# A change to a kernel

A Trainium2 kernel in raw Bass. Each change is traced through the code before it is run; then its result is given, and at the end why.

## The inputs

From the reference program:

~~~python
D_MODEL = 1024
BATCH = 1
SEQ = 256
DEPTH = 1
HEAD_DIM = 64
FOX_HEADS = 8
DIFF_HEADS = 4
FOX_WIDTH = FOX_HEADS * HEAD_DIM
DIFF_WIDTH = DIFF_HEADS * 2 * HEAD_DIM
MIX_WIDTH = FOX_WIDTH + DIFF_WIDTH
IN_WIDTH = 3 * FOX_WIDTH + FOX_HEADS + 3 * DIFF_WIDTH
D_FF = ((8 * D_MODEL // 3 + 255) // 256) * 256
BLOCK_Q = 128
EPS = 1e-6
PLE_DIM = 256
SGU_CHUNK = 128
SGU_GROUPS = 8
SGU_WIDTH = D_MODEL
SGU_GROUP_DIM = SGU_WIDTH // SGU_GROUPS
ATT_HEADS = 16
ATT_WIDTH = ATT_HEADS * HEAD_DIM
MOBA_BLOCK = 256
MOBA_TOPK = 3
Q_CHUNK = 64
REL_BUCKETS = 32
REL_MAX_DIST = 1024
D_FF_2 = 4 * D_MODEL
SPLITS = (SGU_WIDTH, SGU_WIDTH, ATT_WIDTH, ATT_WIDTH, ATT_WIDTH, D_MODEL, D_MODEL)
IN_COLS = sum(SPLITS)
_gather_blocks = jax.vmap(jax.vmap(lambda blocks, idx: blocks[idx]))
_drawn_inputs = setup_inputs
def setup_inputs(seed=0):
    out = dict(first_inputs(seed))
    for name, value in second_inputs(seed + 1).items():
        if name != "x":
            out[name + "_2"] = value
    return out
def setup_inputs(seed=0):
    import zlib
    import numpy as np
    out = dict(_drawn_inputs(seed))
    spreads = {}
    factors = {'ln1_g': 8.0,
     'ln2_g': 8.0,
     'b_f': 8.0,
     'fox_qk_g': 8.0,
     'diff_qk_g': 8.0,
     'diff_lam': 3.128,
     'diff_norm_g': 25.732,
     'ln_v_g_2': 41.912,
     'ln_v_b_2': 64.0,
     'norm_ple_g_2': 200.0,
     'norm_mix_g_2': 8.0,
     'b_sgu_spatial_2': 8.0,
     'rel_bias_2': 27.093,
     'norm_ffn_g_2': 8.0,
     'p_2': 8.0,
     'w_ple_gate_2': 8.0,
     'w_ple_proj_2': 8.0}
    for name, (base, spread) in spreads.items():
        noise = np.random.default_rng([zlib.crc32(name.encode()), seed]).standard_normal(out[name].shape)
        drawn = base * np.exp(spread * noise) if base else spread * noise
        out[name] = __import__('jax').numpy.asarray(drawn.astype(out[name].dtype))
    for name, factor in factors.items():
        out[name] = (out[name] * factor).astype(out[name].dtype)
    return out
~~~

## The kernel

This version passes the check below. Parts that the changes do not touch are left out, as marked.

~~~python
from contextlib import ExitStack
from math import exp as _exp
import numpy as np
import concourse.bass as bass
from concourse import mybir
F32 = mybir.dt.float32
F32R = mybir.dt.float32r
ALU = mybir.AluOpType
ACT = mybir.ActivationFunctionType
AX = mybir.AxisListType.X
P = 128
D = 1024
S = 256
TB = S // P
KC = D // P
HD = 64
FOX, DIFF, MOBA = 8, 4, 16
GATE = HD + FOX
W = 512
DFF = 2816
DFF2 = 4096
EPS = 1e-6
MASKED = -1e30
BUCKETS = 32
LAM_INIT = 0.8 - 0.6 * _exp(0.0)
SKEW = 384
RAW, SPL = 5, 3
C_ID, C_MASK, C_ALIBI, C_HOT = 0, 128, 384, 1408
C_ALL = C_HOT + SKEW
V_LN1, V_B1, V_LN2, V_MIX, V_FFN, V_PLE, V_BS, V_QK, V_DN = 0, 8, 24, 32, 40, 48, 56, 64, 68
V_ALL = 69
V_EARLY = V_LN2
V_C = V_ALL + 3
PAIRS = FOX // 2 + DIFF + MOBA // 2
FOX_P, DIFF_P = FOX // 2, DIFF
BETWEEN = {"fox": (2, 1, 2, 1, 2), 1: (2, 1, 2, 1, 1), 2: (3, 1, 1, 0, 1), 3: (2, 0, 2, 0, 1),
           "diff": (2, 0, 1, 0, 1), 7: (1, 0, 1, 0, 2),
           "moba": (2, 0, 1, 0, 1), 8: (2, 0, 1, 0, 0), 15: (2, 1, 1, 1, 1)}
def kind_of(u):
    return "fox" if u < FOX_P else "diff" if u < FOX_P + DIFF_P else "moba"
def plan():
    tiles, slabs, order = [], [], []
    def tile(name, n, chunks, operand, width=W):
        tiles.append(dict(name=name, n=n, K=chunks, operand=operand, width=width))
        return len(tiles) - 1
    def slab(T, weight, col, k0, chunks=4, width=W):
        s = len(slabs)
        slabs.append(dict(weight=weight, row=k0 * P, chunks=chunks, col=col, cols=width))
        return [("piece", dict(T=T, k=k0 + j, slab=s, off=j * width, first=j == 0, last=j == chunks - 1))
                for j in range(chunks)]
    def whole(name, n, weight, col, operand, width=W):
        T = tile(name, n, KC, operand, width)
        return slab(T, weight, col, 0, 4, width) + slab(T, weight, col, 4, 4, width) + [("evac", T)]
    def long(name, n, weight, operand, chunks):
        T = tile(name, n, chunks, operand)
        out = []
        for k0 in range(0, chunks, 4):
            out += slab(T, weight, n * W, k0, min(4, chunks - k0))
        return out + [("evac", T)]
    def halves(name, weight, col, operand, ahead, between, after=()):
        Ts = [tile(name, n, KC, operand) for n in range(2)]
        out = slab(Ts[0], weight, col, 0) + ahead + slab(Ts[1], weight, col + W, 0) + between
        for n, T in enumerate(Ts):
            out += slab(T, weight, col + n * W, 4) + [("evac", T)] + (after[n] if after else [])
        return out
    def insert(items, *at):
        out = list(items)
        for pos, steps in sorted(at, reverse=True, key=lambda x: x[0]):
            out[pos:pos] = steps
        return out
    def attention(us, filler, late=()):
        filler = list(filler)
        def fill(n):
            out = []
            while n > 0 and filler:
                it = filler.pop(0)
                out.append(it)
                n -= it[0] in ("piece", "ada")
            while filler and filler[0][0] not in ("piece", "ada"):
                out.append(filler.pop(0))
            return out
# ... lines 82 to 100 left out
    def turns(kind, n, pairs):
        return [("turn", (kind, n, h)) for h in pairs]
    def parts(kind, n, pairs):
        return [("part", (kind, n, h)) for h in pairs]
    ada = [("ada", j) for j in range(3 * KC)]
    fox = [tile("fox", n, KC, "h") for n in range(2)]
    def column(j):
        return [("col", j), ("part0", j)]
    def rows(j):
        return [("chunk", j), ("rows", j)]
# ... lines 111 to 113 left out
    for j in range(KC):
        slabs.append(dict(weight="w_in", row=j * P, chunks=1, col=0, cols=2 * W))
        pair = [("piece", dict(T=fox[n], k=j, slab=j, off=n * W, first=n == 0, last=n == 1)) for n in range(2)]
        if j < KC - 2:
# ... lines 118 to 133 left out
    tail += insert(fill, *[(j, [ada[10 + j]]) for j in range(8)])
    order += [("scores", 0), ("heads", 1), ("lam", 0)] + tail[:3]
    tail = tail[3:]
    order += attention(list(range(FOX_P + DIFF_P)), tail, ada[18:20] + [("grow", 0)])
    order += [("diffnorm", 0)] + ada[20:21] + turns("diff", 0, (0, 1)) + ada[21:22]
    order += slab(wo[0], "w_out", 0, 4) + [("evac", wo[0])]
    order += insert(slab(wo[1], "w_out", W, 4), (1, [("sums", (1, 0))])) + [("evac", wo[1]), ("sums", (1, 1))] + ada[22:24]
    order += [("mod", 2), ("norm", 1)]
    order += turns("norm", 1, (0, 1)) + parts("norm", 1, (0, 1)) + turns("norm", 1, (2, 3)) + parts("norm", 1, (2, 3))
    late = []
# ... lines 144 to 170 left out
    most = slab(wo[0], "w_out_2", 0, 0) + slab(wo[1], "w_out_2", W, 0)
    order += attention(list(range(FOX_P + DIFF_P, PAIRS)), gates, most[:3])
    order += [("merge", 1)] + most[3:6] + turns("merge", 1, (0, 1)) + most[6:]
    order += slab(wo[0], "w_out_2", 0, 4) + [("evac", wo[0])]
    order += insert(slab(wo[1], "w_out_2", W, 4), (2, [("sums", (3, 0)), *turns("norm", 3, (0, 1))]))
    order += [("evac", wo[1]), ("sums", (3, 1)), ("norm", 3)]
    order += halves("ff1", "w_ff1_2", 0, "h", turns("norm", 3, (2, 3)), [])
    turns2 = [turns("hid2", n, (0, 1)) for n in range(DFF2 // W)]
    for n in range(2, DFF2 // W):
        now = whole("ff1", n, "w_ff1_2", n * W, "h")
        order += insert(now, (4, turns2[n - 1] if n > 2 else turns2[0] + turns2[1]))
    order += insert(long("ff2", 0, "w_ff2_2", "hid", DFF2 // P), (4, turns2[-1]), (10, [("pT", 0)]))
    order += insert(long("ff2", 1, "w_ff2_2", "hid", DFF2 // P), (6, [("sums", (4, 0)), *turns("norm", 4, (0, 1))]))
    for n in (0, 1):
        order += long("ple_proj", n, "w_ple_proj_2", "p", 2) + [[("sums", (4, 1)), ("norm", 4)], []][n]
# ... lines 186 to 206 left out
TILES, SLABS, ORDER, TURNS = plan()
assert [p["slab"] for kind, p in ORDER if kind == "piece" and p["first"]] == list(range(len(SLABS)))
LAST_SLAB = {p["T"]: p["slab"] for kind, p in ORDER if kind == "piece"}
STREAM = [it for it in ORDER if it[0] in ("split", "ada", "chunk")]
STREAM_AT = {it: n for n, it in enumerate(STREAM)}
def transfers(it):
    return 2 if it[0] == "chunk" else 1
def spread(ap, n):
    return bass.AP(tensor=ap.tensor, offset=ap.offset, ap=[list(d) for d in ap.ap] + [[0, n]])
def backwards(ap):
    d = [list(x) for x in ap.ap]
    step, n = d[-1]
    return bass.AP(tensor=ap.tensor, offset=ap.offset + step * (n - 1), ap=d[:-1] + [[-step, n]])
def twice(ap):
    d = [list(d) for d in ap.ap]
    return bass.AP(tensor=ap.tensor, offset=ap.offset, ap=[d[0], [0, TB], d[1]])
def slabs_before(step, operand):
    n = 0
    for it in ORDER:
        if it == step:
            return n
        if it[0] == "piece" and it[1]["last"] and TILES[it[1]["T"]]["operand"] == operand:
            n = it[1]["slab"] + 1
    raise ValueError(step)
def turned_head(u, i):
    k = kind_of(u)
    if k == "fox":
        return 2 * u + i
    if k == "diff":
        return FOX + u - FOX_P
    return FOX + DIFF + 2 * (u - FOX_P - DIFF_P) + i
def pair_of_turned(j):
    if j < FOX:
        return j // 2
    if j < FOX + DIFF:
        return FOX_P + j - FOX
    return FOX_P + DIFF_P + (j - FOX - DIFF) // 2
def build(nc, A, out):
    ctx = ExitStack()
    with ctx:
        def sem(name):
            return ctx.enter_context(nc.semaphore(name))
        def sb(name, shape, dt=F32, where=None):
            return (where or ctx).enter_context(nc.sbuf_tensor(name, shape, dt))
        PS = ctx.enter_context(nc.psum_tensor("PS", [P, 8, W], F32))
        skew = nc.dram_tensor("skew_dram", [MOBA, SKEW], F32, kind="Internal")
        raw = sb("raw", [P, RAW, 4 * W])
        whi = sb("whi", [P, SPL, 4 * W], F32R)
        wlo = sb("wlo", [P, SPL, 4 * W], F32R)
        hT = sb("hT", [P, 2, KC, S], F32R)
        qT = sb("qT", [P, 2, 2, S], F32R)
        gk = ExitStack()
        kT = sb("kT", [P, 2, 2, S], F32R, gk)
        gk.close()
        pin = sb("pin", [P, TB, W])[:, :, 0:2 * P]
        x = sb("x", [P, TB, D])
        con = sb("con", [P, C_ALIBI])
        identr = sb("identr", [P, P], F32R)
        col = sb("col", [P, V_C + KC])
        cond32 = sb("cond32", [P, KC, 32])
        sel = sb("sel", [P, 1])
        lam = sb("lam", [P, 6])
        expo = sb("expo", [P, 16])
        mod = sb("mod", [P, 3, W])
        nmax = sb("nmax", [P, 2 * PAIRS, TB])
        lsum = sb("lsum", [P, 2 * PAIRS, TB])
        rinv = sb("rinv", [P, 2 * PAIRS, TB])
        nss = sb("nss", [P, 6, TB, 2])
        nrs = sb("nrs", [P, 6, TB])
        nrs2 = sb("nrs2", [P, 6, TB])
        ident = con[:, C_ID:C_ID + P]
        mask = con[:, C_MASK:C_MASK + 2 * P]
        g = ExitStack()
        tok1 = sb("tok1", [P, 6, TB, W], F32, g)
        sq = sb("sq", [P, TB, W], F32, g)
        gg = ExitStack()
        aff1 = sb("aff1", [P, 2, S], F32, gg)
        gg.close()
        mixT = sb("mixT", [P, 2, KC, S], F32R, g)
        alibi = sb("alibi", [P, DIFF, 2 * P], F32, g)
        AB = sb("AB", [P, 4, KC], F32, g)
        wfg = tok1[:, 5].rearrange("p t w -> p (t w)")[:, 0:KC * GATE].rearrange("p (k h) -> p k h", k=KC)
        wfgs = sb("wfgs", [P, 2, KC, GATE], F32R, g)
        bf = sb("bf", [GATE, 1], F32, g)
        fgt = sb("fgt", [GATE, 4, S], F32, g)
        ones = sb("ones", [GATE, S], F32, g)
        valT = sb("valT", [P, S], F32, g)
        cumq = sb("cumq", [P, TB, FOX], F32, g)
        ncum = sb("ncum", [P, 2, S], F32R, g)
        hss = sb("hss", [P, 4, TB * 8], F32, g)
        hrs = sb("hrs", [P, 4, TB * 8], F32, g)
        dss = sb("dss", [P, TB * DIFF], F32, g)
        drs = sb("drs", [P, TB * DIFF], F32, g)
        od = tok1[:, 1]
        g1row = tok1[:, 0].rearrange("p t w -> p (t w)")
        gg = ExitStack()
        vec = sb("vec", [V_ALL, P], F32, gg)
        crow = sb("crow", [KC, P], F32, gg)
        lamb = sb("lamb", [P, 4, HD], F32, gg)
        lprod = sb("lprod", [P, 2, HD], F32, gg)
        cond = sb("cond", [P, 2, KC], F32, gg)
        hot = sb("hot", [BUCKETS + 1, SKEW], F32, gg)
        table = sb("table", [BUCKETS + 1, MOBA], F32, gg)
        relrow = sb("relrow", [MOBA, SKEW], F32, gg)
        gg.close()
        gg = ExitStack()
        _ = sb("setup_space", [P, 1472], F32, gg)
        xn1 = sb("xn1", [P, TB, D], F32, gg)
        gg.close()
        gg = ExitStack()
        _ = sb("relrow_space", [P, 1024], F32, gg)
        sc1 = sb("sc1", [P, 2, 2, 3 * P], F32, gg)
        pt1 = sb("pt1", [P, 2, 3 * P], F32, gg)
        mcum = sb("mcum", [P, 2, 3 * P], F32, gg)
        gg.close()
        g.close()
        g = ExitStack()
        hidT1 = sb("hidT1", [P, 2, DFF // P, S], F32R, g)
        hid1 = sb("hid1", [P, 2, TB, W], F32, g)
        th1 = sb("th1", [P, TB, W], F32, g)
        xnb = sb("xnb", [P, TB, D], F32, g)
        affb = sb("affb", [P, 4, S], F32, g)
        g2row = sb("g2row", [P, D], F32, g)
        tmpb = affb[:, :, :].rearrange("p c s -> p (c s)").rearrange("p (t w) -> p t w", t=TB)
        g.close()
        g = ExitStack()
        tok2 = sb("tok2", [P, 3, TB, D], F32, g)
        ub = sb("ub", [P, TB, D], F32, g)
        vb = sb("vb", [P, TB, D], F32, g)
        toep = sb("toep", [P, MOBA, 2 * P], F32, g)
        sc2 = sb("sc2", [P, 2, 2, 3 * P], F32, g)
        pt2 = sb("pt2", [P, 2, 3 * P], F32, g)
        wsT = sb("wsT", [P, 8, P], F32, g)
        ws = sb("ws", [P, 8, P], F32, g)
        th2 = ws[:, :, :].rearrange("p g s -> p (g s)").rearrange("p (t w) -> p t w", t=TB)
        ybT = wsT[:, 0:2, :].rearrange("p g s -> p (g s)")
        bn = sb("bn", [P, TB, 2, 6], F32, g)
        mv = sb("mv", [P, TB, 2], F32, g)
        vrs = sb("vrs", [P, TB], F32, g)
        lngb = toep[:, 0:8, :].rearrange("p h k -> p (h k)").rearrange("p (a d) -> p a d", a=2)
        g.close()
        g = ExitStack()
        hid2 = sb("hid2", [P, 2, TB, W], F32, g)
        gg = ExitStack()
        hidT2 = sb("hidT2", [P, 2, DFF2 // P, S], F32R, gg)
        gg.close()
        pp = sb("pp", [P, TB, D], F32, g)
        gfin = sb("gfin", [P, D], F32, g)
        fin = sb("fin", [P, TB, D], F32, g)
        thp = sb("thp", [P, 2, TB, W], F32, g)
        pT = qT[:, :]
        g.close()
        raw_in = [sem(f"raw_in{i}") for i in range(RAW)]
        hi_made = sem("hi_made")
        lo_made = sem("lo_made")
        rows_done = sem("rows_done")
        ada_used = sem("ada_used")
        gemm_done = sem("gemm_done")
        cond_in = sem("cond_in")
        early_in = sem("early_in")
        early_ps = sem("early_ps")
        early_col = sem("early_col")
        first_done = sem("first_done")
        vec_in = sem("vec_in")
        x_in = sem("x_in")
        setup_in = sem("setup_in")
        late_bias_in = sem("late_bias_in")
        rows_ps = sem("rows_ps")
        row_in = sem("row_in")
        col_ps = sem("col_ps")
        sel_made = sem("sel_made")
        ab0_made = sem("ab0_made")
        aff_made = sem("aff_made")
        part_hi = sem("part_hi")
        part_lo = sem("part_lo")
        sums0_made = sem("sums0_made")
        gate_w_in = sem("gate_w_in")
        alibi_in = sem("alibi_in")
        c_ps = sem("c_ps")
        c_col = sem("c_col")
        vec_ps = sem("vec_ps")
        col_made = sem("col_made")
        cond_th = sem("cond_th")
        cond_made = sem("cond_made")
        zeroed = sem("zeroed")
        rel_ps = sem("rel_ps")
        rel_row = sem("rel_row")
        rel_out = sem("rel_out")
        rel_in = sem("rel_in")
        table_set = sem("table_set")
        lam_dot = sem("lam_dot")
        lam_exp = sem("lam_exp")
        lam_made = sem("lam_made")
        mod_in = sem("mod_in")
        mod_T = sem("mod_T")
        ab_made = sem("ab_made")
        g_ps = sem("g_ps")
# ... lines 404 to 429 left out
        heads_hi = sem("heads_hi")
# ... lines 431 to 437 left out
        probs_ps = sem("probs_ps")
        probs_sb = sem("probs_sb")
# ... lines 440 to 487 left out
        def slab_view(t, slot, s):
            m = SLABS[s]
            return t[:, slot, 0:m["chunks"] * m["cols"]]
        def home(s):
            return (s // 2 % SPL, s % 2) if s < KC else ((s - KC // 2) % SPL, 0)
        def split_view(t, s):
            slot, half = home(s)
            return t[:, slot, half * 2 * W:half * 2 * W + SLABS[s]["chunks"] * SLABS[s]["cols"]]
        def slabs_under(s):
            slot, half = home(s)
            under = [e for e in range(s) if home(e)[0] == slot and (e >= KC or s >= KC or home(e)[1] == half)]
            return under[-1] + 1 if under else 0
        def landed(eng, it):
            n = STREAM_AT[it]
            eng.wait_ge(raw_in[n % RAW], 16 * sum(transfers(STREAM[m]) for m in range(n % RAW, n + 1, RAW)))
            return n % RAW
        def bank0(T):
            return 2 * (T % 2)
        def tile_ps(T):
            return PS[:, bank0(T):bank0(T) + TB, 0:TILES[T]["width"]]
        def complete(eng, T):
            if T == 0:
                eng.wait_ge(first_done, 1)
            else:
                eng.wait_ge(gemm_done, LAST_SLAB[T] + 1)
        def by_rows(T):
            return TILES[T]["name"] in ("w_out", "ple") and TILES[T]["n"] == 1
        def rows_complete(eng, T, t):
            if by_rows(T) and t == 0:
                eng.wait_ge(rows_done, 1 if TILES[T]["name"] == "w_out" else 2)
            else:
                complete(eng, T)
# ... lines 520 to 533 left out
        def turn_bank(q):
            return 4 + (q % 4 if q >= 2 else q % 2)
        def chunk_bank(j):
            return 6 + j % 2
        def row_of(j):
            return mod[:, 0, j % 2 * 256:(j % 2 + 1) * 256]
        def turn_of(key):
            kind, n, h = key
# ... lines 542 to 546 left out
            if kind == "diff":
                return od[:, :, c], ((od_made, 1),), mixT, 4 + 2 * h
            if kind == "merge":
                return tok2[:, 0, :, n * W + h * 2 * P:n * W + (h + 1) * 2 * P], ((merged, n + 1),), hT, 4 * n + 2 * h
            if kind == "hid":
                return hid1[:, n % 2, :, c], ((hid_in, n + 1),), hidT1, 4 * n + 2 * h
            return hid2[:, n % 2, :, c], ((hid2_in, n + 1),), hidT2, 4 * n + 2 * h
        def is_affine(key):
            return key[0] == "norm" and key[1] == 1
        def affine(key):
            h = 2 * (key[2] % 2)
            return affb[:, h:h + 2, :]
        def gain_of(key, c):
            kind, n, h = key
            if kind == "norm" and n >= 2:
                v = (V_MIX, V_FFN, V_PLE)[n - 2] + 2 * h + c
                return col[:, v:v + 1]
            if kind == "diff":
                return col[:, V_ALL + 2:V_ALL + 3]
            return 0.5 if kind == "merge" else None
        def heads_of(u):
            k = kind_of(u)
            if k == "moba":
                c = (u - FOX_P - DIFF_P) * P
                return tok2[:, 0, :, c:c + P], tok2[:, 1, :, c:c + P], 0.125, 1.0, (tok2_in, 4)
            j = 0 if k == "fox" else 3
            c = (u if k == "fox" else u - FOX_P) * P
            gq, gk = (V_ALL, V_QK + 1) if k == "fox" else (V_ALL + 1, V_QK + 3)
            return (tok1[:, j, :, c:c + P], tok1[:, j + 1, :, c:c + P],
                    col[:, gq:gq + 1], col[:, gk:gk + 1], (qk_ready, 2 if k == "fox" else 4))
        def scores_sb(u):
            return (sc2 if kind_of(u) == "moba" else sc1)[:, u % 2]
        def probs_T(u):
            return pt2 if kind_of(u) == "moba" else pt1
        def heads_bank(u):
            return 7 if kind_of(u) == "moba" else 4
        def probs_bank(u, n):
            return (4, 6)[n] if kind_of(u) == "moba" else 6
        def grow_bank(i):
            return (5, 6)[i]
        def squares_of(n, t, h):
            if n in (3, 4):
                return mod[:, t, :]
            return (None, xnb, xnb, None, None, fin)[n][:, t, h * W:(h + 1) * W]
        NSETUP = 6
        NROWS = 10
        QB = ((0, P), (P, 3 * P))
        block = ctx.enter_context(nc.Block())
        @block.sync
        def _(sp):
            sp.dma_start(crow[:, :], A["c"].rearrange("a (r q) -> (a r) q", q=P)).then_inc(cond_in, 16)
            sp.dma_start(con[:, C_ID:C_ID + P], A["constants"][:, C_ID:C_ID + P]).then_inc(cond_in, 16)
            for n, it in enumerate(STREAM):
                if it == ("chunk", 0):
# ... lines 601 to 611 left out
                elif it == ("split", 2):
                    for r in (0, HD):
                        sp.dma_start(wfg[:, :, r:r + FOX], A["w_in"][0, :, 3 * W:3 * W + FOX].rearrange("(c p) h -> p c h", p=P)
                                     ).then_inc(gate_w_in, 16)
                if n >= RAW:
                    kind, i = STREAM[n - RAW]
                    if kind == "ada":
                        sp.wait_ge(ada_used, i - KC + 1)
# ... lines 620 to 623 left out
                if it[0] == "chunk":
                    dst = raw[:, n % RAW, :].rearrange("p (k a c) -> p k a c", k=KC, a=2)
                    for a in range(2):
                        c = a * D + it[1] * P
                        sp.dma_start(dst[:, :, a, :], A["w_ada"][0, :, c:c + P].rearrange("(k p) c -> p k c", p=P)
                                     ).then_inc(raw_in[n % RAW], 16)
                    continue
                if it[0] == "ada":
                    pack, k = divmod(it[1], KC)
                    w, dst = A["w_ada"], raw[:, n % RAW, :]
                    src = w[0, k * P:(k + 1) * P, pack * 4 * W:(pack + 1) * 4 * W]
                else:
                    m = SLABS[it[1]]
                    src = A[m["weight"]][0, m["row"]:m["row"] + m["chunks"] * P,
                                         m["col"]:m["col"] + m["cols"]].rearrange("(c p) n -> p c n", p=P)
                    dst = slab_view(raw, n % RAW, it[1]).rearrange("p (c n) -> p c n", c=m["chunks"])
                sp.dma_start(dst, src).then_inc(raw_in[n % RAW], 16)
            for n in range(2 * TB):
                t, h = divmod(n, 2)
# ... lines 643 to 647 left out
        def _(pe):
            reader = {}
            def take(*banks):
                for b in banks:
                    for s, v in reader.pop(b, ()):
                        pe.wait_ge(s, v)
            def products(out_ap, pairs):
                for n, (a, b) in enumerate(pairs):
                    last = pe.matmul(out_ap, a, b, start=(n == 0), stop=(n == len(pairs) - 1))
                return last
# ... lines 658 to 677 left out
            def operand(T, k, t):
                name = TILES[T]["operand"]
                big = hidT1 if TILES[T]["K"] == DFF // P else hidT2
                src = {"h": hT, "mix": mixT, "p": pT, "hid": big}[name]
                return src[:, 0, k, t * P:(t + 1) * P], src[:, 1, k, t * P:(t + 1) * P]
            for it in ORDER:
# ... lines 684 to 694 left out
                    def product(k, off, t):
                        wh = split_view(whi, s)[:, off:off + width]
                        wl = split_view(wlo, s)[:, off:off + width]
                        ah, al = operand(T, k, t)
                        o = PS[:, bank0(T) + t, 0:width]
                        end = k == TILES[T]["K"] - 1
                        pe.matmul(o, ah, wh, start=(k == 0), stop=False)
                        pe.matmul(o, ah, wl, start=False, stop=False)
                        return pe.matmul(o, al, wh, start=False, stop=end)
# ... lines 704 to 721 left out
                elif kind == "cond":
                    pe.wait_ge(cond_in, 32)
                    pe.transpose(PS[:, 5, 0:KC], crow[:, :], ident[0:KC, 0:KC]).then_inc(c_ps, 1)
                    reader[5] = [(c_col, 1)]
                elif kind == "early":
                    pe.wait_ge(early_in, 32)
                    take(5)
                    pe.transpose(PS[:, 5, 0:V_EARLY], vec[0:V_EARLY, :], ident[0:V_EARLY, 0:V_EARLY]).then_inc(early_ps, 1)
                    reader[5] = [(early_col, 1)]
                elif kind == "rows":
# ... lines 732 to 736 left out
                    for k in range(KC):
                        r = 32 * (k % 4)
                        last = pe.matmul(PS[r:r + 32, b, 0:256], cond32[:, k, :], raw[:, slot, k * 256:(k + 1) * 256],
                                         start=k < 4, stop=k >= 4)
                    last.then_inc(rows_ps, 1)
                    reader[b] = [(row_in, i + 1)]
                elif kind == "xT":
# ... lines 744 to 747 left out
                    for t in range(TB):
                        pe.transpose(PS[:, b, t * P:(t + 1) * P], xn1[:, t, i * P:(i + 1) * P], ident)
                    reader[b] = [(aff_made, i + 1)]
                elif kind == "col":
                    pe.wait_ge(row_in, i + 1)
                    if i == 0:
                        pe.wait_ge(sel_made, 1)
                    for a in range(2):
                        last = pe.matmul(PS[:, chunk_bank(i), S + a:S + a + 1], row_of(i)[:, a * P:(a + 1) * P], sel[:, :],
                                         start=True, stop=True)
                    last.then_inc(col_ps, 1)
                elif kind == "vectors":
                    pe.wait_ge(vec_in, 16 * NROWS)
                    take(5)
                    pe.transpose(PS[:, 5, 0:V_ALL], vec[:, :], ident[0:V_ALL, 0:V_ALL]).then_inc(vec_ps, 1)
                    reader[5] = [(col_made, 1)]
                elif kind == "relbias":
# ... lines 765 to 769 left out
                elif kind == "ada":
# ... lines 771 to 774 left out
                    for j in range(4):
                        last = pe.matmul(PS[32 * j:32 * j + 32, 7, :], cond32[:, k, :],
                                         raw[:, slot, j * W:(j + 1) * W], start=(k == 0), stop=(k == KC - 1))
                    if k == KC - 1:
                        reader[7] = [(mod_in, pack)]
                    last.then_inc(ada_used, 1)
                elif kind == "mod":
                    for n, pk in enumerate((1, 2)):
                        pe.wait_ge(mod_in, pk)
                        take(4 + n)
                        for c in range(4):
                            last = pe.transpose(PS[:, 4 + n, c * P:(c + 1) * P], mod[:, pk, c * P:(c + 1) * P], ident)
                    last.then_inc(mod_T, 1)
                    reader[4] = reader[5] = [(ab_made, 1)]
                elif kind == "grow":
# ... lines 790 to 792 left out
                    for j in range(2):
                        r = 32 * (2 * i + j)
                        last = pe.matmul(PS[:, b + j, :], ident[:, r:r + 1].to_broadcast([P, P]), mod[:, 1 + i, :],
                                         start=True, stop=True)
                    last.then_inc(g_ps, 1)
                    reader[b] = reader[b + 1] = [((g1_row, g2_row)[i], 1)]
                elif kind == "turn":
# ... lines 800 to 805 left out
                    for c in range(2):
                        for t in range(TB):
                            o = c * S + t * P
                            last = pe.transpose(PS[:, b, o:o + P], src[:, t, c * P:(c + 1) * P], ident)
                    last.then_inc(turned, 1)
                    reader[b] = [(turn_lo, q + 1)]
# ... lines 812 to 822 left out
                elif kind == "cum":
                    take(5)
                    pe.wait_ge(cum_made, 1)
                    for t in range(TB):
                        last = pe.transpose(PS[:, 5, t * FOX:(t + 1) * FOX], fgt[0:FOX, 3, t * P:(t + 1) * P],
                                            ident[0:FOX, 0:FOX])
                    last.then_inc(cumq_ps, 1)
                    reader[5] = [(cumq_in, 1)]
                elif kind == "heads":
# ... lines 832 to 835 left out
                    for n, src in enumerate((q, k)):
                        for t in range(TB):
                            last = pe.transpose(PS[:, b, n * S + t * P:n * S + (t + 1) * P], src[:, t, :], ident)
                    last.then_inc(heads_ps, 1)
                    reader[b] = [(heads_lo, i + 1)]
                elif kind == "scores":
# ... lines 842 to 848 left out
                    for t, (c0, c1) in enumerate(QB):
                        picks = kind_of(u) == "fox"
                        for m, (qp, kp) in enumerate(((0, 0), (0, 1), (1, 0))):
                            for n, r in enumerate(rows):
                                last = pe.matmul(PS[:, 5 + n, c0:c1], qT[r, slot, qp, t * P:(t + 1) * P],
                                                 kT[r, slot, kp, 0:c1 - c0], start=m == 0, stop=m == 2 and not picks)
                                if (t, m) == (1, 2) and not picks:
                                    last.then_inc(score_ps, 1)
                        for part in range(2 * picks):
                            for n, r in enumerate(rows):
                                pick = identr[r, n * HD + 2 * u + n:n * HD + 2 * u + n + 1].to_broadcast([HD, P])
                                last = pe.matmul(PS[:, 5 + n, c0:c1], pick, ncum[r, part, 0:c1 - c0], start=False,
                                                 stop=part == 1)
# ... lines 862 to 865 left out
                elif kind == "probsT":
# ... lines 867 to 877 left out
                    for m, c in enumerate((0, P, 2 * P)):
                        last = pe.transpose(PS[:, probs_bank(u, n), m * P:(m + 1) * P], src[:, n, c:c + P], ident)
                    last.then_inc(probs_ps, 1)
                    reader[probs_bank(u, n)] = [(probs_sb, j + 1)]
# ... lines 882 to 911 left out
                elif kind == "back":
# ... lines 913 to 915 left out
                    for t in range(TB):
                        last = pe.transpose(PS[:, 4, t * P:(t + 1) * P], ybT[:, t * P:(t + 1) * P], ident)
                    last.then_inc(back_ps, 1)
                    reader[4] = [(yb_in, m + 1)]
                elif kind == "spatial":
                    pe.wait_ge(ws_low, 1)
                    take(4, 5)
                    for gr in range(8):
                        last = pe.transpose(PS[:, 4 + gr // 4, (gr % 4) * P:(gr % 4 + 1) * P], ws[:, gr, :], ident)
                    last.then_inc(ws_ps, 1)
                    reader[4] = reader[5] = [(ws_T, 1)]
# ... lines 927 to 937 left out
                elif kind == "pT":
                    pe.wait_ge(p_in, 16)
                    take(4)
                    for c in range(2):
                        for t in range(TB):
                            last = pe.transpose(PS[:, 4, c * S + t * P:c * S + (t + 1) * P],
                                                pin[:, t, c * P:(c + 1) * P], ident)
                    last.then_inc(p_ps, 1)
                    reader[4] = [(p_lo, 1)]
        @block.scalar
        def _(act):
# ... lines 949 to 952 left out
            def squares(n, h):
                if n == 1:
                    act.wait_ge(rel_out, 16)
                if n in (3, 4):
                    act.wait_ge(sums_made, 4 * (n - 1) + 2 * h)
                for t in range(TB):
                    act.wait_ge(x_done, 2 * (2 * n - 2 + h) + t + 1)
                    act.activation(squares_of(n, t, h), x[:, t, h * W:(h + 1) * W], ACT.Square,
                                   accum_out=nss[:, n, t, h:h + 1]).then_inc(sums_made, 1)
            for it in ORDER:
                kind, i = it
                if kind == "split":
                    slot = landed(act, it)
                    if slabs_under(i):
                        act.wait_ge(gemm_done, slabs_under(i))
                    act.activation(split_view(whi, i), slab_view(raw, slot, i), ACT.Copy).then_inc(hi_made, 1)
                elif kind == "sums0":
                    act.wait_ge(x_in, 16)
                    act.activation(xn1[:, 0, :], x[:, 0, :], ACT.Square, accum_out=nss[:, 0, 0, 0:1]).then_inc(sums0_made, 1)
                elif kind == "rows":
                    act.wait_ge(rows_ps, i + 1)
# ... lines 974 to 979 left out
                elif kind == "cond":
                    act.wait_ge(c_col, 1)
                    act.activation(cond[:, 0, :], col[:, V_C:V_C + KC], ACT.Tanh, scale=0.5).then_inc(cond_th, 1)
                elif kind == "setup":
                    act.wait_ge(zeroed, 1)
                    act.wait_ge(gate_w_in, 32)
                    act.activation(wfgs[:, 0], wfg[:, :, :], ACT.Copy).then_inc(wfg_hi, 1)
                elif kind == "lam":
                    act.wait_ge(lam_dot, 1)
                    act.activation(lam[:, 2:4], lam[:, 0:2], ACT.Exp).then_inc(lam_exp, 1)
                elif kind == "grow":
                    act.wait_ge(g_ps, i + 1)
# ... lines 992 to 996 left out
                elif kind == "norm" and i < 2:
                    act.wait_ge(norm_rs, i + 1)
                    act.activation((xn1, xnb)[i][:, 0, :], x[:, 0, :], ACT.Copy, scale=nrs[:, i, 0:1]).then_inc(xn_act, 1)
                elif kind == "part" or kind == "turn" and not is_affine(i):
                    q = TURNS[i]
# ... lines 1002 to 1030 left out
                elif kind == "heads":
                    u, slot = i, i % 2
                    _, _, gq, gk, _ = heads_of(u)
                    act.wait_ge(heads_ps, u + 1)
                    if u >= 2:
                        act.wait_ge(score_ps, 2 * (u - 1))
                    act.activation(qT[:, slot, 0, :], PS[:, heads_bank(u), 0:S], ACT.Copy, scale=gq)
                    act.activation(kT[:, slot, 0, :], PS[:, heads_bank(u), S:2 * S], ACT.Copy, scale=gk).then_inc(heads_hi, 1)
                elif kind == "scores":
                    sc = scores_sb(i)
                    for n in range(2):
                        a = 2 * i + n
                        for t, (c0, c1) in enumerate(QB):
                            act.wait_ge(smax, 2 * a + t + 1)
                            act.activation(sc[:, n, c0:c1], sc[:, n, c0:c1], ACT.Exp, bias=nmax[:, a, t:t + 1],
                                           scale=-1.0, accum_out=lsum[:, a, t:t + 1]).then_inc(exp_done, 1)
                elif kind == "probsT":
                    u, n = i
# ... lines 1049 to 1053 left out
                elif kind == "values":
                    u, kd = i, kind_of(i)
                    act.wait_ge(value_ps, u + 1)
                    if kd == "fox":
# ... lines 1058 to 1060 left out
                        act.wait_ge(value_in, u + 1)
                        act.activation(mixT[:, 0, u, :], valT[:, :], ACT.Copy).then_inc(mix_hi, 1)
                    elif kd == "moba":
                        m = u - FOX_P - DIFF_P
# ... lines 1065 to 1084 left out
                elif kind == "evac":
                    T = i
                    name, n, width = TILES[T]["name"], TILES[T]["n"], TILES[T]["width"]
                    ps, cols = tile_ps(T), slice(n * W, (n + 1) * W)
                    rs, half_rs = nrs, nrs2
                    def rows(out, func, factor, n):
                        act.wait_ge(norm_rs, n + 1)
                        for t in range(TB):
                            last = act.activation(out[:, t, :], PS[:, bank0(T) + t, :], func, scale=factor[:, n, t:t + 1])
                        return last
# ... lines 1095 to 1140 left out
        def _(dve):
            own = [0]
            def then(ins):
                ins.then_inc(dve_step, 1)
                own[0] += 1
                dve.wait_ge(dve_step, own[0])
            def whole(t):
                return t.bitcast(F32)
            dve.memset(table[BUCKETS:BUCKETS + 1, :], MASKED).then_inc(table_set, 1)
            for it in ORDER:
                kind, i = it
                if kind == "split":
                    slot = landed(dve, it)
                    dve.wait_ge(hi_made, i + 1)
                    if slabs_under(i):
                        dve.wait_ge(gemm_done, slabs_under(i))
                    dve.tensor_tensor(split_view(wlo, i), slab_view(raw, slot, i),
                                      whole(split_view(whi, i)), ALU.subtract).then_inc(lo_made, 1)
                elif kind == "cond":
                    dve.wait_ge(c_ps, 1)
                    dve.tensor_copy(col[:, V_C:V_C + KC], PS[:, 5, 0:KC]).then_inc(c_col, 1)
                    dve.tensor_reduce(sel[:, :], ident[:, 0:P:32], AX, ALU.add).then_inc(sel_made, 1)
                    dve.wait_ge(c_col, 1)
                    dve.wait_ge(cond_th, 1)
                    then(dve.scalar_tensor_tensor(out=cond[:, 1, :], in0=cond[:, 0, :], scalar=1.0,
                                                  in1=col[:, V_C:V_C + KC], op0=ALU.add, op1=ALU.mult))
                    dve.tensor_scalar(cond32[:, :, :], spread(cond[:, 1, :], 32), 0.5, None, ALU.mult
                                      ).then_inc(cond_made, 1)
                elif kind == "early":
                    dve.wait_ge(early_ps, 1)
                    dve.tensor_copy(col[:, 0:V_EARLY], PS[:, 5, 0:V_EARLY]).then_inc(early_col, 1)
                    dve.wait_ge(early_col, 1)
                    dve.tensor_scalar(col[:, V_B1 + KC:V_LN2], col[:, V_B1 + KC:V_LN2], 1.0, None, ALU.add
                                      ).then_inc(ab0_made, 1)
                elif kind == "sums0":
                    dve.wait_ge(x_in, 16)
                    dve.tensor_tensor_reduce(xn1[:, 1, :], x[:, 1, :], x[:, 1, :], 1.0, 0.0, ALU.mult, ALU.add,
                                             nss[:, 0, 1, 0:1]).then_inc(sums0_made, 1)
                elif kind == "col":
                    b = chunk_bank(i)
                    dve.wait_ge(col_ps, i + 1)
                    dve.wait_ge(ab0_made, 1 + i)
                    dve.tensor_scalar(AB[:, 1, i:i + 1], PS[:, b, S:S + 1], col[:, V_B1 + i:V_B1 + i + 1], None, ALU.add)
                    dve.scalar_tensor_tensor(out=AB[:, 0, i:i + 1], in0=PS[:, b, S + 1:S + 2],
                                             scalar=col[:, V_B1 + KC + i:V_B1 + KC + i + 1],
                                             in1=col[:, V_LN1 + i:V_LN1 + i + 1], op0=ALU.add, op1=ALU.mult
                                             ).then_inc(ab0_made, 1)
                    dve.wait_ge(ab0_made, 2 + i)
# ... lines 1189 to 1195 left out
                elif kind == "vectors":
                    dve.wait_ge(vec_ps, 1)
                    then(dve.tensor_copy(col[:, V_LN2:V_ALL], PS[:, 5, V_LN2:V_ALL]))
                    dve.tensor_scalar(col[:, V_ALL:V_ALL + 1], col[:, V_QK:V_QK + 1], HD ** -0.5, None, ALU.mult)
                    dve.tensor_scalar(col[:, V_ALL + 1:V_ALL + 2], col[:, V_QK + 2:V_QK + 3], HD ** -0.5, None, ALU.mult)
                    dve.tensor_scalar(col[:, V_ALL + 2:V_ALL + 3], col[:, V_DN:V_DN + 1], 1.0 - LAM_INIT, None,
                                      ALU.mult).then_inc(col_made, 1)
                elif kind == "setup":
                    dve.wait_ge(cond_in, 32)
                    dve.tensor_copy(identr[:, :], ident)
                    dve.memset(ones[:, :], 1.0)
                    dve.wait_ge(gate_w_in, 32)
                    dve.wait_ge(wfg_hi, 1)
                    dve.tensor_tensor(wfgs[:, 1], wfg[:, :, :], whole(wfgs[:, 0]), ALU.subtract).then_inc(wfg_lo, 1)
                elif kind == "lam":
                    dve.wait_ge(setup_in, 16 * NSETUP)
                    for n in range(2):
                        last = dve.tensor_tensor_reduce(lprod[:, n, :], lamb[:, 2 * n, :], lamb[:, 2 * n + 1, :],
                                                        1.0, 0.0, ALU.mult, ALU.add, lam[:, n:n + 1])
                    last.then_inc(lam_dot, 1)
                    dve.wait_ge(lam_exp, 1)
                    dve.scalar_tensor_tensor(out=lam[:, 4:5], in0=lam[:, 2:3], scalar=LAM_INIT, in1=lam[:, 3:4],
                                             op0=ALU.add, op1=ALU.subtract).then_inc(lam_made, 1)
                elif kind == "relbias":
                    dve.wait_ge(rel_ps, 1)
                    dve.tensor_copy(relrow[:, :], PS[0:MOBA, 4, 0:SKEW]).then_inc(rel_row, 1)
                elif kind == "ada" and i % KC == KC - 1:
                    pack = i // KC
                    dve.wait_ge(ada_used, i - KC + 1)
                    dve.wait_ge(late_bias_in, 16 * 4)
                    dve.tensor_tensor(mod[:, pack, :], PS[:, 7, :], mod[:, pack, :], ALU.add).then_inc(mod_in, 1)
                elif kind == "mod":
                    dve.wait_ge(mod_T, 1)
                    def columns(b, j0):
                        return PS[:, b, :].rearrange("p (c j r) -> p j c r", c=4, j=4)[:, j0:j0 + 2, :, 0]
                    dve.tensor_copy(AB[:, 3, :].rearrange("p (j c) -> p j c", j=2), columns(4, 2))
                    dve.scalar_tensor_tensor(out=AB[:, 2, :].rearrange("p (j c) -> p j c", j=2), in0=columns(5, 0),
                                             scalar=1.0,
                                             in1=col[:, V_LN2:V_LN2 + KC].rearrange("p (j c) -> p j c", j=2),
                                             op0=ALU.add, op1=ALU.mult).then_inc(ab_made, 1)
                elif kind == "norm" and i < 2:
# ... lines 1237 to 1322 left out
                elif kind == "scores":
# ... lines 1324 to 1326 left out
                    for n in range(2):
# ... lines 1328 to 1350 left out
                        for t, (c0, c1) in enumerate(QB):
# ... lines 1352 to 1354 left out
                            dve.tensor_tensor_reduce(made, score, bias[t], -1.0, 3e38,
                                                     ALU.add, ALU.min, nmax[:, a, t:t + 1]).then_inc(smax, 1)
                    for n in range(2):
                        a = 2 * u + n
# ... lines 1359 to 1436 left out
                elif kind == "evac":
                    T = i
# ... lines 1439 to 1498 left out
        def _(pool):
            own = [0]
            def then(ins):
                ins.then_inc(pool_step, 1)
                own[0] += 1
                pool.wait_ge(pool_step, own[0])
            def inverse_root(dst, sums, width):
                then(pool.tensor_scalar(dst, sums, 1.0 / width, EPS, ALU.mult, ALU.add))
                n = dst.shape[-1]
                return pool.tensor_tensor(dst, dst, expo[:, 0:n], ALU.pow)
# ... lines 1509 to 1514 left out
            for it in ORDER:
# ... lines 1516 to 1525 left out
                elif kind == "final":
                    for t in range(TB):
                        c = slice(t, t + 1)
                        pool.wait_ge(sums_made, 4 * 4 + 2 + t + 1)
                        then(pool.tensor_tensor(nss[:, 5, c, 0], nss[:, 5, c, 0], nss[:, 5, c, 1], ALU.add))
                        inverse_root(nrs[:, 5, c], nss[:, 5, c, 0], D).then_inc(norm_rs, 1)
                elif kind == "norm":
                    n = i
# ... lines 1534 to 1546 left out
                    if n == 0:
# ... lines 1548 to 1551 left out
                        for r in (0, HD):
                            pool.dma_start(bf[r:r + FOX, :], A["b_f"].rearrange("a h -> h a")).then_inc(setup_in, 16)
                        pool.dma_start(con[:, C_MASK:C_ALIBI], A["constants"][:, C_MASK:C_ALIBI]).then_inc(setup_in, 16)
                    elif n == 2:
                        pool.wait_ge(gemm_done, slabs_before(("norm", 2), "hid"))
# ... lines 1557 to 1561 left out
                    elif n == 3:
                        pool.wait_ge(score_ps, 2 * PAIRS)
                        pool.dma_start(pin[:, :, :], A["p_2"][0, 0].rearrange("(t p) f -> p t f", p=P)).then_inc(p_in, 16)
                    elif n == 4:
                        pool.wait_ge(gemm_done, slabs_before(("norm", 4), "hid"))
# ... lines 1567 to 1578 left out
                elif kind == "layernorm":
                    pool.wait_ge(mv_made, 1)
                    then(pool.tensor_scalar(vrs[:, :], mv[:, :, 1], 1.0, EPS, ALU.mult, ALU.add))
                    pool.tensor_tensor(vrs[:, :], vrs[:, :], expo[:, 0:TB], ALU.pow).then_inc(vrs_made, 1)
                    pool.wait_ge(ln_in, 32)
                    for t in range(TB):
# ... lines 1585 to 1591 left out
def q_affine(key):
    return key[2]
# ... lines 1594 to 1609 left out
_INS = ["x", "c", "ln1_g", "ln2_g", "w_ada", "b_ada", "w_in", "b_f", "fox_qk_g", "diff_qk_g", "diff_lam",
# ... lines 1611 to 1613 left out
def kernel(**inputs):
# ... lines 1615 to 1618 left out
    for name in _INS + ["constants"]:
        a = constants() if name == "constants" else np.ascontiguousarray(inputs[name])
        arrays[f"in_{name}"] = a
        args[name] = nc.dram_tensor(f"in_{name}", a.shape, mybir.dt.from_np(a.dtype), kind="ExternalInput").ap()
    result = nc.dram_tensor("out_x", (1, S, D), F32, kind="ExternalOutput").ap()
# ... lines 1624 to 1627 left out
~~~

## The check

Each version is built for the chip and then run in the instruction-level simulator with its race detector on. The run must end, and the outputs must be finite and agree with the reference within bounds. A version can fail by a data race, a semaphore race, a deadlock, NaN or inf, wrong values, a read of memory that it has not written, or a refusal by the build. The simulator fills memory that was never written with NaN and refuses most reads of bytes that still belong to an earlier tile.

## Change 1, to the kernel above

~~~diff
--- before.py
+++ after.py
@@ -25,6 +25,7 @@
 LAM_INIT = 0.8 - 0.6 * _exp(0.0)
 SKEW = 384
 RAW, SPL = 5, 3
+STAGE = 18824
 C_ID, C_MASK, C_ALIBI, C_HOT = 0, 128, 384, 1408
 C_ALL = C_HOT + SKEW
 V_LN1, V_B1, V_LN2, V_MIX, V_FFN, V_PLE, V_BS, V_QK, V_DN = 0, 8, 24, 32, 40, 48, 56, 64, 68
@@ -250,39 +251,16 @@
             return (where or ctx).enter_context(nc.sbuf_tensor(name, shape, dt))
         PS = ctx.enter_context(nc.psum_tensor("PS", [P, 8, W], F32))
         skew = nc.dram_tensor("skew_dram", [MOBA, SKEW], F32, kind="Internal")
-        raw = sb("raw", [P, RAW, 4 * W])
         whi = sb("whi", [P, SPL, 4 * W], F32R)
         wlo = sb("wlo", [P, SPL, 4 * W], F32R)
         hT = sb("hT", [P, 2, KC, S], F32R)
-        qT = sb("qT", [P, 2, 2, S], F32R)
-        gk = ExitStack()
-        kT = sb("kT", [P, 2, 2, S], F32R, gk)
-        gk.close()
-        pin = sb("pin", [P, TB, W])[:, :, 0:2 * P]
-        x = sb("x", [P, TB, D])
-        con = sb("con", [P, C_ALIBI])
-        identr = sb("identr", [P, P], F32R)
-        col = sb("col", [P, V_C + KC])
-        cond32 = sb("cond32", [P, KC, 32])
-        sel = sb("sel", [P, 1])
-        lam = sb("lam", [P, 6])
-        expo = sb("expo", [P, 16])
-        mod = sb("mod", [P, 3, W])
-        nmax = sb("nmax", [P, 2 * PAIRS, TB])
-        lsum = sb("lsum", [P, 2 * PAIRS, TB])
-        rinv = sb("rinv", [P, 2 * PAIRS, TB])
-        nss = sb("nss", [P, 6, TB, 2])
-        nrs = sb("nrs", [P, 6, TB])
-        nrs2 = sb("nrs2", [P, 6, TB])
-        ident = con[:, C_ID:C_ID + P]
-        mask = con[:, C_MASK:C_MASK + 2 * P]
         g = ExitStack()
+        mixT = sb("mixT", [P, 2, KC, S], F32R, g)
         tok1 = sb("tok1", [P, 6, TB, W], F32, g)
         sq = sb("sq", [P, TB, W], F32, g)
         gg = ExitStack()
         aff1 = sb("aff1", [P, 2, S], F32, gg)
         gg.close()
-        mixT = sb("mixT", [P, 2, KC, S], F32R, g)
         alibi = sb("alibi", [P, DIFF, 2 * P], F32, g)
         AB = sb("AB", [P, 4, KC], F32, g)
         wfg = tok1[:, 5].rearrange("p t w -> p (t w)")[:, 0:KC * GATE].rearrange("p (k h) -> p k h", k=KC)
@@ -346,16 +324,40 @@
         lngb = toep[:, 0:8, :].rearrange("p h k -> p (h k)").rearrange("p (a d) -> p a d", a=2)
         g.close()
         g = ExitStack()
+        hidT2 = sb("hidT2", [P, 2, DFF2 // P, S], F32R, g)
         hid2 = sb("hid2", [P, 2, TB, W], F32, g)
-        gg = ExitStack()
-        hidT2 = sb("hidT2", [P, 2, DFF2 // P, S], F32R, gg)
-        gg.close()
+        g.close()
+        g = ExitStack()
         pp = sb("pp", [P, TB, D], F32, g)
         gfin = sb("gfin", [P, D], F32, g)
         fin = sb("fin", [P, TB, D], F32, g)
         thp = sb("thp", [P, 2, TB, W], F32, g)
+        g.close()
+        _ = sb("stage_space", [P, STAGE])
+        qT = sb("qT", [P, 2, 2, S], F32R)
+        gk = ExitStack()
+        kT = sb("kT", [P, 2, 2, S], F32R, gk)
+        gk.close()
+        pin = sb("pin", [P, TB, W])[:, :, 0:2 * P]
+        x = sb("x", [P, TB, D])
+        con = sb("con", [P, C_ALIBI])
+        identr = sb("identr", [P, P], F32R)
+        col = sb("col", [P, V_C + KC])
+        cond32 = sb("cond32", [P, KC, 32])
+        sel = sb("sel", [P, 1])
+        lam = sb("lam", [P, 6])
+        expo = sb("expo", [P, 16])
+        mod = sb("mod", [P, 3, W])
+        nmax = sb("nmax", [P, 2 * PAIRS, TB])
+        lsum = sb("lsum", [P, 2 * PAIRS, TB])
+        rinv = sb("rinv", [P, 2 * PAIRS, TB])
+        nss = sb("nss", [P, 6, TB, 2])
+        nrs = sb("nrs", [P, 6, TB])
+        nrs2 = sb("nrs2", [P, 6, TB])
+        ident = con[:, C_ID:C_ID + P]
+        mask = con[:, C_MASK:C_MASK + 2 * P]
         pT = qT[:, :]
-        g.close()
+        raw = sb("raw", [P, RAW, 4 * W])
         raw_in = [sem(f"raw_in{i}") for i in range(RAW)]
         hi_made = sem("hi_made")
         lo_made = sem("lo_made")
~~~

### Trace

1. Hunks in order.
- Hunk 1 adds `STAGE = 18824`.
- Hunk 2 removes `raw`, `qT`, `kT`, `pin`, `x`, `con` and the small persistent tensors from the front. `whi`, `wlo` and `hT` stay first, and `mixT` moves ahead of `tok1`.
- Hunk 3 puts `hidT2` before `hid2`, both in one scope that closes before `pp`, `gfin`, `fin` and `thp`. It then reserves `stage_space`, `[P, STAGE]`, and lays `qT`, `kT`/`pin`, `x` to `nrs2` and `raw` after it.
- No semaphore, wait or PSUM bank changes.

2. Placement rule. A closed ExitStack gives its bytes back, as `kT` and `pin` show. After `hT` every phase therefore starts at 24576 + 24576 + 16384 = 65536, and `stage_space` starts there too. It holds 18824 * 4 = 75296 bytes, so `qT` begins at stage offset 75296. Does every phase fit below that?

3. Later phases, in bytes.
- FFN 1: `hidT1` 45056, `hid1` 8192, `th1` 4096, `xnb` 8192, `affb` 4096, `g2row` 4096, which makes 73728.
- Second layer: `tok2` 24576, `ub` and `vb` 16384, `toep` 16384, `sc2` 6144, `pt2` 3072, `wsT` and `ws` 8192, small ones 120, which makes 74872.
- FFN 2: 65536 + 8192 = 73728.
- Last: 28672.
All four stay under 75296.

4. First phase, common part. `mixT` 16384, `tok1` 24576, `sq` 4096 and `alibi` 4096 give 49152. `AB` 128, `wfgs` 4608, `bf` 4, `fgt` 4096, `ones` 1024, `valT` 1024, `cumq` 64, `ncum` 2048, `hss` and `hrs` 512, `dss` and `drs` 64 bring it to 62724. `aff1` lies inside the closed scope over `alibi`.

5. First phase, nested scopes. The setup tensors take 5760, ending at 68484. `xn1` after `setup_space` 5888 spans 68612 to 76804, which is 1508 bytes into `qT`. The attention scope adds 4096, `sc1` 6144, `pt1` 3072 and `mcum` 3072. `pt1` spans 72964 to 76036 and `mcum` 76036 to 79108. Hence 740 bytes of `pt1` and all of `mcum` lie on `qT`, at 75296 to 79392. Alignment padding only pushes the phase tail further.

6. Are these tensors dead while `qT` is live? For `xn1`, the overlap is the end of token block 1. The `xT` transposes read it to build `hT`, and the heads need the GEMM made from `hT`, so that pair is separated in time. For `pt1` the answer differs. `probs_T(u)` returns `pt1` for fox and diff pairs, with no slot by pair. `pt1[:, 1]` starts at 74500, so its columns from 199 on lie on `qT[:, 0, 0, 0:185]`, the high q of even pairs.

7. Trips of `qT`. Pair 0 uses slot 0 at 75296 to 77344 and pair 1 slot 1 at 77344 to 79392; pair 2 returns to slot 0. ACT writes with `act.wait_ge(heads_ps, u + 1)` and, for u >= 2, `act.wait_ge(score_ps, 2 * (u - 1))`. For u = 2 that means score_ps 2, pair 0's scores. It does not name value_ps or any reader of `pt1`. The order pipelines `("scores", 0), ("heads", 1)`, so heads run ahead of an earlier pair's probabilities and values. The `attention` body is partly left out, so the exact interleaving is not known.

8. `mcum` spans both slots: block 0 at 76036 to 77572 covers the rest of slot 0, and block 1 at 77572 to 79108 lies in slot 1. Its writer is in left-out lines. For any use across fox pairs the two `qT` slots are alternately being filled or read by PE, while the existing waits were drawn for separate buffers. At u = 1 ACT and the low-part writer fill slot 1 after pair 0's scores.

9. Could in-order PE completion order the pairs? It covers PE against PE. It does not order an ACT write of `qT` against a PE read of `pt1` queued after the transposes that satisfied heads_ps, nor a copy into `pt1` against score matmuls queued after the transposes it copies from. Even where other waits serialise them, the later write replaces live q values.

10. Space. Persistent tensors after the stage are about 26972 and `raw` 40960, so the total is 65536 + 75296 + 67932 = 208764, under about 208 KiB. The build has room. The stack allocator sees `stage_space` closed off properly and does not compare it with the released phase tensors.

11. Other moved aliases: `pin` still covers only `kT`, and its DMA waits score_ps 2 * PAIRS. `hidT2` now lies under `hid2` instead of on `pp`, which separates more.

12. Forecast: the reserve is 3812 bytes short of the first phase, so live `qT` shares bytes with `pt1` and `mcum` with no waits drawn for it. The race detector should report this first. Corrupted scores are the second possibility, if left-out waits happen to order every access.

Verdict before the run: it fails with a data race (chance of passing: 5 in 100).

### Result

The version failed with a data race.

~~~text
RaceCondition: Single-core race (core 0)
WRITE(pt1) without proper synchronization with prior op READ(qT) which is DVE instruction #120, but this WRITE is only synchronized with DVE instructions through #112.
Prior Instruction I-6678 : DVE TensorScalarPtr wait:S[heads_hi]>=3 out=[dt.float32r@qT_set+256:[[1024, 128], [1, 256]]] in=[dt.float32@PS_set+2048:[[4096, 128], [1, 256]], dt.float32@col_set+69:[[80, 128], [1, 1]], dt.float32@qT_set:[[1024, 128], [1, 256]]] op0=AluOpType.mult reverse0=False op1=AluOpType.subtract reverse1=False apply_transpose=False is_tensor_scalar_addr=False is_scalar_tensor_tensor=True is_tensor_tensor_scan=False negate_second_output=False 
Current Instruction I-5487 : ACT Activation wait:S[probs_ps]>=2 out=[dt.float32@pt1_set+384:[[768, 128], [1, 384]]] in=[dt.float32@PS_set+3072:[[4096, 128], [1, 384]], 0, 1, 0] func=ActivationFunctionType.Copy  update:S[probs_sb]++1
~~~

## Trying a fix

Steps 5 to 7: `pt1_set+384` is `pt1[:, 1]`, whose tail lies on `qT` slot 0, read by DVE #120 for `heads_hi` >= 3, pair 2. `STAGE` must cover the attention scope: 79108 bytes, or 79136 with `bf` padded to 32; 19784 words does.

~~~diff
--- before.py
+++ after.py
@@ -26,5 +26,5 @@
 SKEW = 384
 RAW, SPL = 5, 3
-STAGE = 18824
+STAGE = 19784
 C_ID, C_MASK, C_ALIBI, C_HOT = 0, 128, 384, 1408
 C_ALL = C_HOT + SKEW
~~~

With 79136 bytes reserved, `pt1` and `mcum` end before `qT`, and `xn1` does too. The total rises to 212604 bytes before padding, about 212672 with 32-byte padding, still below about 212,800. The former layout needed the same sum of persistent tensors and longest phase, and it built. The remaining risk is the reordering of `mixT` and of `hidT2` with `hid2`, where left-out waits may matter; `gfin` and `pp` keep their places relative to `hidT2`. Chance of passing: 91 in 100.

The patched version passed the check.

The run confirms that a reserve of 79136 bytes removes the overlap and fits the build; it was not run on a chip. The patch cures the fault without adding any wait. It gives up 3840 bytes of the smaller stage and leaves about 200 bytes under about 212,800 before padding. The 32-byte padding behind 79136 rests on no printed line. No run tested the moves of `mixT` and `hidT2` alone.

## Why change 1 failed

The rule that decides the case, no unordered accesses by two engines to shared bytes where one of them is a write, comes from the check. Before the change `qT` had its own bytes, so no wait between its readers and the writes of `pt1` was needed. A chip would be harmed: the Trainium skill's architecture page says engines run in parallel and synchronise only through semaphores. ACT's queue likely also holds pair 2's high q write before this copy, so the copy would replace q values that pair 2's scores still need (not run).

The trace in hindsight. The forecast was right, and steps 5 and 6 decided it; both recount correctly before padding.

Step 10 is false in "stage_space closed off properly": it is entered in `ctx` and stays open; the sums there hold.

Step 11 is false in "instead of on `pp`": `pp` restarts at the same base as `hidT2`, so it still overlaps it.

Step 9 claims too much in its last sentence: where waits put the last use of one buffer before the first write of the other, no live q value is replaced.

Steps 7 and 8 rested on the left-out `attention` body and `mcum` lines. The message settles that heads for pair 2 meet pair 0's probabilities, through a DVE read that step 7 did not name. The second fault, `mcum` on `qT`, is absent from the patched version; no run shows whether it would race.

To carry over. When scoped buffers are moved below a hand-sized reserve, add up every nested scope in bytes and compare the largest with the reserve; for any shortfall, check that each buffer's values are dead before the other is written, and that waits or explicit drains order it so, also where one engine, like ACT here, writes both.
